# A change to a kernel

A Trainium2 kernel in raw Bass. Each change is traced through the code before it is run; then its result is given, and at the end why.

## The inputs

From the reference program:

~~~python
D_MODEL = 1024
BATCH = 1
SEQ = 512
DEPTH = 1
GRID_W = 64
CTX_LEN = 256
RET_HEADS = 4
RET_DK = 128
RET_DV = 128
RET_CHUNK = 128
GLA_HEADS = 4
GLA_DK = 64
GLA_DV = 128
GLA_RANK = 16
GLA_TAU = 16.0
GLA_CHUNK = 64
RET_WIDTH = RET_HEADS * RET_DV
GLA_WIDTH = GLA_HEADS * GLA_DV
D_MIX = RET_WIDTH + GLA_WIDTH
D_FF = 2816
N_MOD = 9
ROPE_BASE = 10000.0
EPS = 1e-6
IN_WIDTHS = (RET_HEADS * RET_DK, RET_HEADS * RET_DK, RET_WIDTH, RET_WIDTH,
             GLA_HEADS * GLA_DK, GLA_HEADS * GLA_DK, GLA_WIDTH, GLA_WIDTH, GLA_RANK, GLA_RANK)
IN_COLS = sum(IN_WIDTHS)
IN_SPLITS = tuple(int(v) for v in np.cumsum(IN_WIDTHS)[:-1])
N_ATTN_HEADS = 8
HEAD_DIM = 64
ATTN_WIDTH = N_ATTN_HEADS * HEAD_DIM
N_RG_BLOCKS = 8
RG_WIDTH = 512
RG_BLOCK = RG_WIDTH // N_RG_BLOCKS
MIX_WIDTH = ATTN_WIDTH + RG_WIDTH
IN_COLS_2 = 3 * ATTN_WIDTH + 2 * RG_WIDTH
DILATED_PATTERNS = ((128, 1), (512, 4), (2048, 16))
BAND_BLOCK = 64
ROPE_THETA = 10000.0
CONV_WIDTH = 4
RG_C = 8.0
def setup_inputs(seed=0):
    out = dict(first_inputs(seed))
    for name, value in second_inputs(seed + 1).items():
        if name != "x":
            out[name + "_2"] = value
    return out
def setup_inputs(seed=0):
    import zlib
    import numpy as np
    out = dict(_drawn_inputs(seed))
    spreads = {}
    factors = {'norm1_w': 5.843,
     'ret_norm_w': 6.61,
     'gla_norm_w': 6.976,
     'norm3_w': 6.271,
     'rg_a_b_2': 8.0,
     'rg_x_b_2': 8.0,
     'norm_cross_g_2': 8.0,
     'norm_mem_g_2': 6.988,
     'norm_mlp_g_2': 5.491}
    for name, (base, spread) in spreads.items():
        noise = np.random.default_rng([zlib.crc32(name.encode()), seed]).standard_normal(out[name].shape)
        drawn = base * np.exp(spread * noise) if base else spread * noise
        out[name] = jnp.asarray(drawn.astype(out[name].dtype))
    for name, factor in factors.items():
        out[name] = (out[name] * factor).astype(out[name].dtype)
    return out
~~~

## The kernel

This version passes the check below. Parts that the changes do not touch are left out, as marked.

~~~python
import math
from contextlib import ExitStack
import numpy as np
import concourse.bass as bass
from concourse import mybir
P = 128
D = 1024
KC = D // P
LAT, CTX = 512, 256
TOK = LAT + CTX
HALF = TOK // 2
DFF = 2816
# ... lines 13 to 15 left out
DFF2 = 4096
NMOD = 9
EPS = 1e-6
RING = 4
# ... lines 20 to 27 stand in the diff
assert sum(L1_SIZES) == FF
L1_UP = [sum(2 * g + 4 for g in L1_SIZES[:n]) for n in range(len(L1_SIZES))]
L1_DOWN = [L1_UP[n] + 2 * g for n, g in enumerate(L1_SIZES)]
PAIR0 = [sum(L1_SIZES[1:n]) for n in range(len(L1_SIZES))]
# ... lines 32 to 53 left out
N_PANELS = P_MLP + 2 * DFF2 // P
# ... lines 55 to 62 left out
N_VEC = _n
# ... lines 64 to 75 left out
DH = 64
# ... lines 77 to 79 left out
SCORE_BANKS = (0, 1, 6, 7)
# ... lines 81 to 86 left out
LR_COLS = 48
LR_ROWS = 112
# ... lines 89 to 95 left out
def build(nc, x_t, ctx_t, cond, ada_t, vecs, panels, lr_w, gate_w, decays, rope_grid, u_tab, level_masks, diag2, ident_h,
          ada_p, cond_t, mem_t, positions, rope_pp_h, window_bias, rg_w, out):
    f32, f32r, bf16, i32 = mybir.dt.float32, mybir.dt.float32r, mybir.dt.bfloat16, mybir.dt.int32
    ACT, ALU, AX = mybir.ActivationFunctionType, mybir.AluOpType, mybir.AxisListType
    ds = bass.ds
    with ExitStack() as stack:
        KB = 1024
        origin = -(-nc.sbuf_base // 64) * 64
        def at(name, cols, offset, dt=f32, rows=P):
            return nc.alloc_sbuf_tensor_at(name, [rows, cols], dt, offset=origin + offset)
        R_RAW, R_HI, R_LO, R_XL, R_XC, R_H, R_G = 0, 16 * KB, 32 * KB, 48 * KB, 64 * KB, 72 * KB, 120 * KB
        R_TMP, R_ADA, R_VEC = 168 * KB, 180 * KB, 202 * KB
        raw = at("raw", RING * PANEL, R_RAW)
        whi = at("whi", RING * PANEL, R_HI, f32r)
        wlo = at("wlo", RING * PANEL, R_LO, f32r)
        x_lat = at("x_lat", KC * LAT, R_XL)
        x_ctx = at("x_ctx", KC * CTX, R_XC)
        h_hi = at("h_hi", KC * TOK, R_H, f32r)
        h_lo = at("h_lo", KC * TOK, R_H + 24 * KB, f32r)
        g_hi = at("g_hi", KC * TOK, R_G, f32r)
        g_lo = at("g_lo", KC * TOK, R_G + 24 * KB, f32r)
        R_MORE = 207 * KB + 896
        g1_hi = at("g1_hi", 4 * TOK, R_G, f32r)
        g1_lo = at("g1_lo", 4 * TOK, R_G + 12 * KB, f32r)
        h32 = [at(f"h32_{kc}", TOK, R_G + (18 + 6 * (kc % 4) + 3 * (kc // 4)) * KB) for kc in range(KC)]
        t_hi = [at(f"t_hi{j}", 3 * HALF, R_G + 24 * KB + j * 4608, f32r) for j in range(4)]
        t_lo_at = [R_G + 42 * KB] + [R_MORE + j * 4608 for j in range(3)]
        t_lo = [at(f"t_lo{j}", 3 * HALF, t_lo_at[j], f32r) for j in range(4)]
        t32 = [at(f"t32_{j}", 3 * HALF, t_lo_at[j]) for j in range(4)]
        t4 = [at(f"t4_{e}", 2 * HALF, R_TMP + (3 + 6 * e) * KB) for e in range(2)]
        up_b = at("up_b", TOK, R_TMP)
        p7s = at("p7s", HALF, R_TMP + 6 * KB)
# ... lines 128 to 135 stand in the diff
        cond_w = at("cond_w", 32 * KC, R_TMP + 10 * KB + 128)
        ada_prod = at("ada_prod", D, R_ADA + 20 * KB, bf16)
        vec = at("vec", N_VEC, R_VEC)
# ... lines 139 to 146 stand in the diff
        ones_k = at("ones_k", P, R_VEC + 1824)
        lr_raw = at("lr_raw", KC * LR_COLS, R_VEC + 2368)
        gate_sb = [at("gate_sb_f", 256, R_VEC + 3904, rows=LR_ROWS), at("gate_sb_b", 256, R_MORE + 13824, rows=LR_ROWS)]
        ident = at("ident", P, R_VEC + 5440)
        rq = at("rq", HEADS * LAT, R_G)
        rk = at("rk", HEADS * TOK, R_G + 8 * KB)
        rg = at("rg", HEADS * LAT, R_G + 20 * KB)
        gg = at("gg", HEADS * LAT, R_G + 28 * KB)
        gf = at("gf", 2 * TOK, R_G + 36 * KB)
# ... lines 156 to 195 left out
        lsig = at("lsig", 16, R_VEC + 1568)
# ... lines 197 to 231 left out
        rg_h = at("rg_h", 2 * LAT, R_TMP)
        ps = stack.enter_context(nc.psum_tensor("ps", [P, 8 * 512], f32))
        def bank(b, n=512, c0=0):
            return ps[:, b * 512 + c0:b * 512 + c0 + n]
        sems = {}
        def sem(name):
            sems[name] = stack.enter_context(nc.semaphore(name))
            return sems[name]
        raw_ready = [sem(f"raw_ready{s}") for s in range(RING)]
# ... lines 241 to 247 stand in the diff
        condt_loaded, condt_ready, ada_mods = sem("condt_loaded"), sem("condt_ready"), sem("ada_mods")
        act_chain, dve_chain = sem("act_chain"), sem("dve_chain")
        mods_ready = sem("mods_ready")
        silu_done, up_evac, ghi_done, g_ready, down_evac = (sem(n) for n in ("silu_done", "up_evac", "ghi_done", "g_ready", "down_evac"))
        sq_ready, sum_done, stats_ready, root_ready, diag_ready, rstd_ready, xn_ready, hhi_done, h_ready = (
            sem(n) for n in ("sq_ready", "sum_done", "stats_ready", "root_ready", "diag_ready", "rstd_ready", "xn_ready", "hhi_done",
                             "h_ready"))
        out_done = sem("out_done")
        small_loaded = sem("small_loaded")
        mem_loaded, pos_loaded, win2_evac, cs_arg, cs_ready, rope2_done, bias_loaded, rg_loaded, cq_evac = (
            sem(n) for n in ("mem_loaded", "pos_loaded", "win2_evac", "cs_arg", "cs_ready", "rope2_done", "bias_loaded", "rg_loaded", "cq_evac"))
        a_scores, a_max, a_exp, a_prob, a_trans, a_copied, a_values = (
            sem(n) for n in ("a_scores", "a_max", "a_exp", "a_prob", "a_trans", "a_copied", "a_values"))
        rg_conv, rg_gates, rg_sig, rg_la, rg_exp, rg_v, rg_root, rg_hid = (
            sem(n) for n in ("rg_conv", "rg_gates", "rg_sig", "rg_la", "rg_exp", "rg_v", "rg_root", "rg_hid"))
        ls_exp, lsig_ready = sem("ls_exp"), sem("lsig_ready")
        lr_lo_done = sem("lr_lo_done")
        lr_split, lr_pe, lr_act, gate_act, gate_dve = (sem(n) for n in ("lr_split", "lr_pe", "lr_act", "gate_act", "gate_dve"))
        win_evac, rope_loaded, rope_done, u_loaded, masks_loaded = (
            sem(n) for n in ("win_evac", "rope_loaded", "rope_done", "u_loaded", "masks_loaded"))
        decay_made, exp_ready, s_ready, s_evac, pv_done = (sem(n) for n in ("decay_made", "exp_ready", "s_ready", "s_evac", "pv_done"))
        o_ready, o_copied, osq_ready, var_ready, oroot_ready, o_scaled, ohi_done, mix_ready = (
            sem(n) for n in ("o_ready", "o_copied", "osq_ready", "var_ready", "oroot_ready",
                             "o_scaled", "ohi_done", "mix_ready"))
        means_ready, rows_ready = sem("means_ready"), sem("rows_ready")
        mem_squared, mem_summed, mem_stats, mem_root, mem_inverse, mem_hi, mem_ready = (
            sem(n) for n in ("mem_squared", "mem_summed", "mem_stats", "mem_root", "mem_inverse", "mem_hi", "mem_ready"))
        lat_rows, gelu_done = sem("lat_rows"), sem("gelu_done")
        cum_ready, hdiag_ready, spread_ready = sem("cum_ready"), sem("hdiag_ready"), sem("spread_ready")
        rv_copied = sem("rv_copied")
        pair_rows = sem("pair_rows")
        last_ready = sem("last_ready")
        keys_ready = sem("keys_ready")
        h32_done, t_sums, t_rounded, t_ready, t4_rounded, t4_ready = (
            sem(n) for n in ("h32_done", "t_sums", "t_rounded", "t_ready", "t4_rounded", "t4_ready"))
        s_made, s_hi, s_lo, prod_done, seeded, x_silu, b_made, p1_made, g1_rounded, out_half = (
            sem(n) for n in ("s_made", "s_hi", "s_lo", "prod_done", "seeded", "x_silu", "b_made", "p1_made", "g1_rounded", "out_half"))
        qk_copied, v_centred = sem("qk_copied"), sem("v_centred")
        d_ready, x_ready, qk_ready, unit_ready, unit_dve, unit_act, ctx_arg, ctx_exp = (
            sem(n) for n in ("d_ready", "x_ready", "qk_ready", "unit_ready", "unit_dve", "unit_act", "ctx_arg", "ctx_exp"))
# ... lines 288 to 292 left out
        def halves(T):
            return [(0, 0, HALF), (1, HALF, HALF)] if T == TOK else [(0, 0, T)]
# ... lines 295 to 298 left out
        def apart_means():
            return ps[:, :].rearrange("p (t n) -> p t n", n=2 * 512)[:, :, 512:513].rearrange("p t o -> p (t o)")
# ... lines 301 to 308 left out
        def hidden_at(kc, token):
            return kc * TOK + token
        def vcol(name, j=0, n=1):
            return vec[:, VEC_AT[name] + j:VEC_AT[name] + j + n]
# ... lines 313 to 332 left out
        norms = [Norm(0, TOK, (sc(0), sc(1)), (md(0, 0), md(1, 0))),
                 Norm(1, TOK, (sc(2), sc(3)), (md(0, 3), md(1, 3))),
                 Norm(2, LAT, (sc(4),), (md(0, 6),)),
                 Norm(3, LAT, (vc("final_norm_w"),), None, True),
                 Norm(4, LAT, (sc(0),), None),
                 Norm(5, LAT, (vc("norm_cross_g_2"),), None),
# ... lines 339 to 393 left out
        SELF = attention_items(8, aq, ak, av, DH, LAT, 0, 0, 12)
# ... lines 395 to 414 left out
        WIN_BANK = {n: 2 * (first % RING) for n, (_, first, _) in enumerate(WIN)}
# ... lines 416 to 420 left out
        def unit_bank(u, a):
            return 4 * ((u + 1) % 2) + 2 * a
        def scores_of(a):
# ... lines 424 to 447 stand in the diff
                    sp.wait_ge(ada_used, ada_rows(k - ADA_RING + 1))
                sp.dma_start(ada_w[:, j * D:(j + 1) * D], ada_t[k]).then_inc(ada_ready[j], 16)
            def first_panel(p):
                s = p % RING
                if p >= RING:
                    sp.wait_ge(lo_done, p - RING + 1)
                    sp.dma_start(raw[:, s * PANEL:(s + 1) * PANEL], panels[p]).then_inc(raw_ready[s], 16)
# ... lines 455 to 475 left out
            with sp.Fori(P_WIN // RING, N_PANELS // RING) as i:
                for s in range(RING):
                    sp.wait_ge(lo_done, (i - 1) * RING + s + 1)
                    sp.dma_start(raw[:, s * PANEL:(s + 1) * PANEL],
                                 panels[ds(i * RING + s, 1)].rearrange("a p n -> (a p) n")).then_inc(raw_ready[s], 16)
            for kc in range(KC):
                sp.wait_ge(xn_ready, norms[7].xn0 + kc + 1)
                sp.dma_start(out[0, :, kc * LAT:(kc + 1) * LAT], x_lat[:, kc * LAT:(kc + 1) * LAT]).then_inc(out_done, 16)
            sp.wait_ge(out_done, 16 * KC)
        @block.gpsimd
        def _(pool):
            def gla_distances():
                for hp in range(2):
                    pool.wait_ge(cum_ready, hp + 1)
                    pool.wait_ge(panel_done, done(P_WOUT - 1))
                    for u in range(1, TOP + 1):
# ... lines 492 to 497 left out
                        for d in range(2):
                            c = (d if h < P else 2 + d) * LAT
                            src = cum[:, c:c + LAT].rearrange("p (n h) -> p n h", h=2 * h)
# ... lines 501 to 512 left out
            def low_operand(m, j):
# ... lines 514 to 520 left out
                else:
                    ins.then_inc(lo_done, 2)
            low_part(0, 0)
            low_part(1, 1)
            pool.wait_ge(h_ready, KC)
# ... lines 526 to 545 left out
        def _(act):
            chain = [0]
            def link(ins):
                chain[0] += 1
                ins.then_inc(act_chain, 1)
                act.wait_ge(act_chain, chain[0])
            def round_panel(s, turn, p_done=None):
                act.wait_ge(raw_ready[s], turn * 16)
                if p_done is not None:
                    act.wait_ge(panel_done, done(p_done))
                sl = slice(s * PANEL, (s + 1) * PANEL)
                act.activation(whi[:, sl], raw[:, sl], ACT.Copy).then_inc(hi_done, 1)
            def round_ahead(p0, i, c):
                q = p0 + c + 2
# ... lines 560 to 566 stand in the diff
                    act.wait_ge(sum_done, m.n * (KC - 1) + kc - 2)
                buf = act_a[:, 0:TOK] if kc == 0 else squares[kc % 2]
                for xs, n, c0, _ in m.segs():
                    ins = act.activation(buf[:, c0:c0 + n], xs[:, kc * n:(kc + 1) * n], ACT.Square)
                ins.then_inc(sq_ready, 1)
            def scaled_hi(m, kc):
                act.wait_ge(down_evac, x_final(m.n) + kc + 1)
                act.activation(split_of(m)[0][:, kc * LAT:(kc + 1) * LAT], x_lat[:, kc * LAT:(kc + 1) * LAT], ACT.Copy,
                               scale=m.A[0](kc)).then_inc(hhi_done, 1)
            def late_root(m):
                act.wait_ge(stats_ready, m.n + 1)
                act.activation(rms[:, 0:LT], bank(1, LT), ACT.Sqrt, bias=eps_t).then_inc(root_ready, 1)
            def square_both(kc):
# ... lines 580 to 584 left out
                act.activation(scaled, x, ACT.Square, scale=vcol("final_norm_w", kc)).then_inc(sq_ready, 1)
            def memory_squares():
                act.wait_ge(mem_loaded, 16)
                act.activation(mem_sq[:, :], x_ctx[:, :], ACT.Square).then_inc(mem_squared, 1)
            def memory_root():
                act.wait_ge(mem_stats, 1)
                act.activation(mem_rms[:, :], bank(7, 2), ACT.Sqrt, bias=eps_t).then_inc(mem_root, 1)
            def memory_hi():
                for kc in range(KC):
                    act.activation(h_hi[:, KC * LAT + kc * CTX:KC * LAT + (kc + 1) * CTX], x_ctx[:, kc * CTX:(kc + 1) * CTX], ACT.Copy,
                                   scale=vcol("norm_mem_g_2", kc)).then_inc(mem_hi, 1)
            def mix_root():
# ... lines 597 to 600 left out
                act.activation(r_mem[:, :], bank(5, CTX), ACT.Copy).then_inc(lat_rows, 1)
            def norm_parts(m):
                act.wait_ge(stats_ready, m.n + 1)
                act.activation(rms[:, 0:TILES], bank(4, TILES), ACT.Sqrt, bias=eps_t).then_inc(root_ready, 1)
                for j, (_, n, c0, _) in enumerate(m.segs()):
                    for kc in range(KC):
                        act.wait_ge(xn_ready, m.xn0 + j * KC + kc + 1)
                        b = (kc % 2) * TOK + c0
                        act.activation(h_hi[:, m.at(kc, c0):m.at(kc, c0) + n], prod[:, b:b + n], ACT.Identity, bias=m.B[j](kc))\
                            .then_inc(hhi_done, 1)
                    if j == 0:
# ... lines 612 to 630 stand in the diff
                    act.wait_ge(xn_ready, m.xn0 + kc + 1)
                    b = (kc % 2) * TOK
                    for j, (_, n, c0, _) in enumerate(m.segs()):
                        o = h_hi[:, m.at(kc, c0):m.at(kc, c0) + n]
                        if m.B is None:
                            ins = act.activation(o, prod[:, b + c0:b + c0 + n], ACT.Copy)
                        else:
                            ins = act.activation(o, prod[:, b + c0:b + c0 + n], ACT.Identity, bias=m.B[j](kc))
                    ins.then_inc(hhi_done, 1)
                    if m.n == 0:
# ... lines 641 to 648 stand in the diff
                f_per = RING // per_f
                def hidden(i, early=False):
                    for u in range(f_per):
# ... lines 652 to 657 left out
                        if not G["gated"]:
                            act.wait_ge(up_evac, f + 3)
                            act.activation(prod[:, b:b + T], act_a[:, b:b + T], ACT.Square)
                            act.activation(g_hi[:, ds(fo, T)], act_a[:, b:b + T], ACT.Square).then_inc(ghi_done, 1)
# ... lines 662 to 665 left out
                        src, dst = outputs(b0, T), columns_of(act_a, b, T)
                        act.activation(dst, src, ACT.Silu).then_inc(silu_done, 1)
                        act.wait_ge(up_evac, f + 3)
                        act.activation(g_hi[:, ds(fo, T)], prod[:, b:b + T], ACT.Copy).then_inc(ghi_done, 1)
                apart = G["n"] == 0 and G["layer"] == 2
# ... lines 671 to 795 left out
            def head_hi(j):
# ... lines 797 to 799 left out
                src = rg[:, j * LAT:(j + 1) * LAT]
# ... lines 801 to 813 left out
            def gate_unit(n):
# ... lines 815 to 819 left out
                for b in range(2):
                    ins = act.activation(y[:, b * HALF:(b + 1) * HALF], bank(1 + 4 * hp + 2 * b, HALF), ACT.Identity,
                                         bias=vcol(("gla_gate_b_f", "gla_gate_b_b")[d], hp))
# ... lines 823 to 954 left out
            def unit_copy(hp, u):
                for m in (-1,) if u == 2 else (MASKED, TOP - 1, TOP) if u == TOP else ():
# ... lines 957 to 963 left out
                    for a in range(2):
# ... lines 965 to 967 left out
                        elif m == MASKED:
                            c0 = a * TILES * LAT
                            dst = s_gla[:, c0:c0 + LT * (LAT + P)].rearrange("p (t i) -> p t i", t=LT)
                            src = bank(b).rearrange("p (t i) -> p t i", t=LT)
# ... lines 972 to 1065 left out
            def exponential(A, n):
# ... lines 1067 to 1072 left out
                src = row if A is SELF else bank(SCORE_BANKS[n % 4], A["keys"])
# ... lines 1074 to 1120 left out
            def cross_queries():
                for j in range(4):
                    q = P_CQ + j + 2
                    round_panel(q % RING, q // RING + 1, q - RING)
                    if j == 0:
# ... lines 1126 to 1133 stand in the diff
            act.wait_ge(condt_loaded, 16)
# ... lines 1135 to 1140 stand in the diff
            act.wait_ge(cond_loaded, 16)
            act.activation(cond_b[:, :], cond_b[:, :], ACT.Silu).then_inc(cond_ready, 1)
            first_layer()
# ... lines 1144 to 1148 left out
            act.dma_start(x_ctx[:, :], mem_t).then_inc(mem_loaded, 16)
            act.dma_start(pos_i[:, :], positions.partition_broadcast(P)).then_inc(pos_loaded, 16)
# ... lines 1151 to 1183 left out
        def _(dve):
            chain = [0]
            def link(ins):
                chain[0] += 1
                ins.then_inc(dve_chain, 1)
                dve.wait_ge(dve_chain, chain[0])
# ... lines 1190 to 1202 left out
                    link(dve.tensor_tensor(mods[:, c:c + n], mods[:, c:c + n], vcol("ada_b", parts[0] * KC, n), ALU.add))
            def norm_scale(j, row, part, w):
                link(dve.scalar_tensor_tensor(scales[:, j * KC:(j + 1) * KC], mod(row, part), 1.0, vcol(w, 0, KC), ALU.add, ALU.mult))
# ... lines 1206 to 1236 left out
            def scaled_lo(m, kc):
                dve.wait_ge(hhi_done, H_BEFORE[m.n] + kc + 1)
                hi, lo = (a[:, kc * LAT:(kc + 1) * LAT] for a in split_of(m))
                dve.scalar_tensor_tensor(lo, x_lat[:, kc * LAT:(kc + 1) * LAT], m.A[0](kc), hi.bitcast(f32), ALU.mult, ALU.subtract)\
                    .then_inc(h_ready, 1)
            def norm_parts(m):
                token_factors(m)
                dve.wait_ge(rstd_ready, m.spreads + 1)
                for j, (xs, n, c0, _) in enumerate(m.segs()):
                    for kc in range(KC + 1):
# ... lines 1247 to 1250 left out
                        if kc > 0:
# ... lines 1252 to 1256 left out
                            dve.scalar_tensor_tensor(h_lo[:, sl], prod[:, b:b + n], m.B[j](k), h_hi[:, sl].bitcast(f32), ALU.add, ALU.subtract)\
                                .then_inc(h_ready, 1)
                            dve.wait_ge(h_ready, H_BEFORE[m.n] + j * KC + k + 1)
# ... lines 1260 to 1265 left out
            def norm(m):
                if m.n:
                    token_factors(m)
                dve.wait_ge(rstd_ready, m.spreads + 1)
# ... lines 1270 to 1275 stand in the diff
                            o = xs[:, kc * n:(kc + 1) * n] if m.last else prod[:, b + c0:b + c0 + n]
                            ins = dve.scalar_tensor_tensor(o, xs[:, kc * n:(kc + 1) * n], m.A[j](kc), bank(6 + j, n),
                                                           ALU.mult, ALU.mult)
                        ins.then_inc(xn_ready, 1)
                    if kc > 0 and not m.last:
                        k = kc - 1
                        b = (k % 2) * TOK
                        dve.wait_ge(hhi_done, H_BEFORE[m.n] + k + 1)
                        dve.wait_ge(xn_ready, m.xn0 + k + 1)
                        for j, (_, n, c0, _) in enumerate(m.segs()):
                            sl = slice(m.at(k, c0), m.at(k, c0) + n)
                            src = prod[:, b + c0:b + c0 + n]
                            if m.B is None:
                                ins = dve.tensor_tensor(h_lo[:, sl], src, h_hi[:, sl].bitcast(f32), ALU.subtract)
                            else:
                                ins = dve.scalar_tensor_tensor(h_lo[:, sl], src, m.B[j](k), h_hi[:, sl].bitcast(f32),
# ... lines 1292 to 1297 stand in the diff
                dve.wait_ge(mem_squared, 1)
                dve.tensor_reduce(out=mem_sum[:, :], in_=mem_sq[:, :].rearrange("p (k n) -> p n k", k=KC), axis=AX.X, op=ALU.add)\
                    .then_inc(mem_summed, 1)
            def memory_lo():
                for kc in range(KC):
                    dve.wait_ge(mem_hi, kc + 1)
                    sl, src = slice(KC * LAT + kc * CTX, KC * LAT + (kc + 1) * CTX), x_ctx[:, kc * CTX:(kc + 1) * CTX]
                    ins = dve.scalar_tensor_tensor(h_lo[:, sl], src, vcol("norm_mem_g_2", kc), h_hi[:, sl].bitcast(f32), ALU.mult, ALU.subtract)
# ... lines 1306 to 1309 left out
            def final_rows():
                dve.wait_ge(rstd_ready, 5)
                for kc in range(KC):
                    x = x_lat[:, kc * LAT:(kc + 1) * LAT]
                    dve.scalar_tensor_tensor(x, x, vcol("final_norm_w", kc), bank(3), ALU.mult, ALU.mult).then_inc(xn_ready, 1)
            def hidden_up(G):
                T, cols = G["T"], token_cols(G["T"])
                per_f = 2 if G["gated"] else 1
                f_per = RING // per_f
                with dve.Fori(0, G["g"] // f_per) as i:
                    for u in range(f_per):
# ... lines 1321 to 1326 left out
                        if G["gated"]:
                            dve.tensor_tensor(columns_of(prod, b, T), columns_of(act_a, b, T), outputs(4 * u + 2, T), ALU.mult).then_inc(up_evac, 1)
# ... lines 1329 to 1410 left out
                link(dve.tensor_tensor(mods[:, 72 + 24:72 + 40], mods[:, 72 + 24:72 + 40], vcol("ada_b", 24, 16), ALU.add))
# ... lines 1412 to 1483 left out
            def hidden_down(G):
                T = G["T"]
# ... lines 1486 to 1555 left out
            def head_lo(j):
                dve.wait_ge(ohi_done, j + 1)
                sl = slice(j * LAT, (j + 1) * LAT)
                src = rg[:, sl] if j < HEADS else o_pair[j % 2][:, :]
# ... lines 1560 to 1658 left out
            def gla():
# ... lines 1660 to 1680 left out
                def masked(hp, u):
# ... lines 1682 to 1686 left out
                    for a in range(2):
                        c0 = a * TILES * LAT
                        dst = s_gla[:, c0:c0 + LT * (LAT + P)].rearrange("p (t i) -> p t i", t=LT)[:, :, 0:P]
                        src = bank(unit_bank(u, a)).rearrange("p (t i) -> p t i", t=LT)
# ... lines 1691 to 1877 left out
            def rg_scans(c):
# ... lines 1879 to 1889 left out
                sl = slice(c * LAT, (c + 1) * LAT)
                dve.tensor_tensor(ru[:, sl], rg_h[:, 0:LAT], ry[:, sl], ALU.mult).then_inc(rg_hid, 1)
                dve.wait_ge(rg_hid, c + 1)
            def recurrent_lo(c):
                dve.wait_ge(ohi_done, 8 + c + 1)
                sl = slice((4 + c) * LAT, (5 + c) * LAT)
                dve.tensor_tensor(o_lo[:, sl], ru[:, c * LAT:(c + 1) * LAT], o_hi[:, sl].bitcast(f32), ALU.subtract).then_inc(mix_ready, 1)
            dve.sem_inc(up_evac, 2)
# ... lines 1898 to 1917 stand in the diff
            input_projection()
            retention()
            gla()
            residual(P_WOUT, L1_OUTS, 2, norms[2])
            norm(norms[2])
# ... lines 1923 to 1960 left out
        def _(pe):
# ... lines 1962 to 1976 left out
            def first_pair(p0, banks, h_base, cols, at_=h_at, hi=h_hi, lo=h_lo, late=None):
                for c in range(2):
                    pe.wait_ge(lo_done, p0 + c + 1)
                for kc in range(KC):
                    pe.wait_ge(h_ready, h_base + kc + 1)
                    for c in range(2):
                        w = slice(c * PANEL + kc * P, c * PANEL + (kc + 1) * P)
                        for j, (wt, a) in enumerate(((whi, hi), (whi, lo), (wlo, hi))):
                            for b, c0, n in cols:
                                ins = pe.matmul(bank(banks[c] + b, n), wt[:, w], a[:, at_(kc, c0):at_(kc, c0) + n],
                                                start=kc == 0 and j == 0, stop=kc == KC - 1 and j == 2)
                        if kc == KC - 1:
                            ins.then_inc(panel_done, 1)
                    if late is not None and kc == (3 if late.n == 4 else 4):
                        late_stats(late)
            def late_stats(m):
                pe.wait_ge(sum_done, (m.n + 1) * (KC - 1))
                if m.n == 4:
                    for t in range(2 * LT):
                        src = act_a[:, t * P:(t + 1) * P] if t < LT else prod[:, TOK + (t - LT) * P:TOK + (t - LT + 1) * P]
# ... lines 1997 to 2017 left out
            def late_spread(m):
                pe.wait_ge(diag_ready, m.spreads + 1)
                for t in range(LT):
                    ins = spread(bank(3, P, t * P), t)
# ... lines 2022 to 2034 stand in the diff
                    for t in range(LT):
# ... lines 2036 to 2058 stand in the diff
                    if part:
                        pe.wait_ge(lo_done, s + 1)
                    for kc in range(KC):
                        w = slice(s * PANEL + kc * P, s * PANEL + (kc + 1) * P)
                        for j, a in enumerate(acts):
                            for b, c0, n in cols:
                                ins = pe.matmul(bank(2 * s + b, n), wt[:, w], a[:, at_(kc, c0):at_(kc, c0) + n],
                                                start=part == 0 and kc == 0 and j == 0, stop=part == 1 and kc == KC - 1)
                ins.then_inc(panel_done, 1)
            def first_product(m, j):
# ... lines 2069 to 2071 left out
                else:
                    pe.wait_ge(lo_done, p + 2)
# ... lines 2074 to 2109 left out
            def first_down(n):
# ... lines 2111 to 2118 left out
                for d in range(4):
                    pe.wait_ge(lo_done, L1_DOWN[n] + d + 1)
# ... lines 2121 to 2131 left out
                    for e in range(2):
                        for kc in range(g):
                            ins = chunk(d, e, kc)
                        if e == 0:
                            ins.then_inc(out_half, 1)
                        else:
# ... lines 2138 to 2144 stand in the diff
                    if p % 2 == 0:
                        pe.wait_ge(up_evac, p // 2 + 1)
                    panel_product(p % RING, 2 * (p % RING), h_hi, h_lo, cols, at_=hidden_at).then_inc(panel_done, 1)
                first_down(0)
# ... lines 2149 to 2152 left out
            def hidden_up(G, h_base):
                cols = halves(G["T"])
# ... lines 2155 to 2157 left out
                def panel(i, s):
# ... lines 2159 to 2162 left out
                    pe.wait_ge(lo_done, G["p_up"] + i * RING + s + 1)
                    panel_product(s, 2 * s, h_hi, h_lo, cols, at_=at_).then_inc(panel_done, 1)
# ... lines 2165 to 2176 left out
            def hidden_down(G):
                cols = halves(G["T"])
# ... lines 2179 to 2202 left out
            def gate_step(n):
                if n == 2:
                    pe.wait_ge(lr_lo_done, 1)
                    for j, (b, c0, nn) in enumerate(token_cols(TOK)):
                        for kc in range(KC):
                            if j:
                                pe.wait_ge(h_ready, H_BEFORE[1] + KC + kc + 1)
                            both = ((LR_ROWS, h_hi), (LR_COLS, h_lo))
# ... lines 2211 to 2233 left out
            def project(n, b0, last_use):
                kind, first, n_p = WIN[n]
                T = TOK if kind in ("rk", "gk") else LAT
# ... lines 2237 to 2386 left out
            def input_projection2():
# ... lines 2388 to 2391 left out
                for n, (kind, first, n_p) in enumerate(WIN2[2:], 2):
                    cols = token_cols(LAT)
# ... lines 2394 to 2529 left out
            def cross_queries():
                pe.wait_ge(down_evac, x_final(5) + 6)
                first_pair(P_CQ, (0, 2), H_BEFORE[5], token_cols(LAT), hi=c_hi, lo=c_lo, late=norms[5])
                for j in range(2, 4):
                    pe.wait_ge(lo_done, P_CQ + j + 1)
                    panel_product(j, 2 * j, c_hi, c_lo, token_cols(LAT)).then_inc(panel_done, 1)
                pe.wait_ge(cq_evac, 4)
            def cross_output():
                for c in range(RING):
                    pe.wait_ge(lo_done, P_CO + c + 1)
# ... lines 2540 to 2543 left out
            def mixed_part(c, k0, k1):
                if k0 == 0:
                    pe.wait_ge(lo_done, P_WOUT + c + 1)
# ... lines 2547 to 2553 left out
            def residual(p0, o0, a_hi, a_lo, n_k, ready, first=0):
                with pe.Fori(first, KC // RING) as i:
                    for c in range(RING):
                        pe.wait_ge(down_evac, o0 + i * RING + c + RING + 1)
                        pe.wait_ge(lo_done, p0 + i * RING + c + 1)
# ... lines 2559 to 2567 stand in the diff
            retention()
            gla()
            mixed_residual()
            norm(norms[2])
# ... lines 2572 to 2579 left out
            for c in range(1, RING):
                pe.wait_ge(lo_done, P_WOUT2 + c + 1)
# ... lines 2582 to 2613 left out
def window_tables():
# ... lines 2615 to 2619 left out
    bias = np.where(times > 0, np.log(np.maximum(times, 1)) * DH ** 0.5, -1e30)
    bias = bias.reshape(LT, P, LAT).transpose(1, 0, 2).reshape(P, LT * LAT)
    return {"rope_pp_h": pp, "window_bias": bias.astype(np.float32)}
def kernel(**inputs):
# ... lines 2624 to 2630 left out
    vecs = np.zeros((P, N_VEC), np.float32)
# ... lines 2632 to 2636 left out
    panels = np.zeros((N_PANELS, P, PANEL), np.float32)
    at = [0]
# ... lines 2639 to 2672 left out
    for c0 in range(1536, 2048, P):
# ... lines 2674 to 2678 left out
    for c0 in (2304, 2304 + P, 2048, 2048 + P, *range(3072, 3584, P)):
# ... lines 2680 to 2686 left out
    for c0 in range(1536, 2560, P):
        put(w2, 0, KC, c0)
    for c0 in (0, 512):
# ... lines 2690 to 2694 left out
    for c0 in range(0, 512, P):
# ... lines 2696 to 2714 left out
    for z in range(2):
        for g, name in enumerate(("rg_a_w_2", "rg_x_w_2")):
            for n in range(8):
                r = slice(64 * (n % 2), 64 * (n % 2) + 64)
                rg_w[r, z, g, n // 2, r] = a[name][0, z, n]
    cond = np.concatenate([a["c"][0], a["c_ctx"]])
    lr_w, gate_w = np.zeros((P, KC, LR_COLS), np.float32), np.zeros((LR_ROWS, 512), np.float32)
    for d, name in enumerate(("gla_gate_w_f", "gla_gate_w_b")):
# ... lines 2723 to 2729 stand in the diff
        "cond": cond,
        "ada_t": np.ascontiguousarray(a["ada_w"][0].T.reshape(NMOD * KC, P, D)),
        "vecs": vecs,
        "panels": panels,
        "lr_w": lr_w.reshape(P, KC * LR_COLS),
        "gate_w": gate_w,
        "decays": np.concatenate([a["ret_decay_f"][0], a["ret_decay_b"][0]]),
# ... lines 2737 to 2751 left out
~~~

## The check

Each version is built for the chip and then run in the instruction-level simulator with its race detector on. The run must end, and the outputs must be finite and agree with the reference within bounds. A version can fail by a data race, a semaphore race, a deadlock, NaN or inf, wrong values, a read of memory that it has not written, or a refusal by the build. The simulator fills memory that was never written with NaN and refuses most reads of bytes that still belong to an earlier tile. The race detector takes semaphore waits and drains, with what follows from them, as order. Queue order serves between TensorE's matmuls and transposes, except in the row-tile case below; on another engine it does not order a compute instruction's write after an earlier compute instruction's read, whatever the distance. It also counts as data races, when nothing orders them, two engines on one PSUM bank and 32-partition quadrant, reads included; two matmuls from different row tiles of one tiling mode into one bank and quadrant; and two Pool instructions in which different Q7 cores both read or both write the same 16 partitions, the cores being counted from each operand's start partition. A wait on an engine's compute instruction covers its earlier compute instructions. Most reads of SBUF or PSUM bytes last written under another tensor's name are refused, padding included.

## Change 1, to the kernel above

~~~diff
--- before.py
+++ after.py
@@ -20,8 +20,7 @@
 PANEL = KC * P
 ADA_RING = 3
 ADA_PE = 16
-ADA_COLS = ADA_PE * P
-ADA_TILES = ADA_COLS // 512
+ADA_COLS = 2 * P
 ADA_BOTH = 40
 N_FFN = sum(2 * g + KC for g in FF_GROUPS)
 L1_SIZES = (4, 4, 4, 4, 2, 4)
@@ -128,8 +127,9 @@
         s3 = at("s3", 512, R_TMP + 3 * KB)
         act_a = at("act_a", 2 * TOK, R_TMP)
         prod = at("prod", 2 * TOK, R_TMP + 6 * KB)
-        ada_f = [at(f"ada_f{kc}", ADA_COLS, R_H + 8 * kc * KB if kc < 6 else R_G + (24 + 8 * (kc - 6)) * KB) for kc in range(KC)]
-        ada_row = at("ada_row", 512, R_G + 6 * KB)
+        ada_at = (R_MORE, R_H + 6 * KB, R_H + 30 * KB, R_G + 33 * KB, R_H + 15 * KB, R_H + 39 * KB, R_G, R_G + 8 * KB)
+        ada_f = [at(f"ada_f{k}", KC * ADA_COLS, ada_at[k]) for k in range(KC)]
+        ada_row = [at(f"ada_row{b}", ADA_COLS, R_G + (16 + b) * KB) for b in range(2)]
         ada_w = at("ada_w", ADA_RING * D, R_ADA)
         cond_b = at("cond_b", 2 * D, R_ADA + 12 * KB)
         cond_s = at("cond_s", 2 * KC, R_TMP + 10 * KB)
@@ -139,8 +139,8 @@
         mods = at("mods", 2 * NMOD * KC, R_VEC + 800)
         scales = at("scales", 5 * KC, R_VEC + 1408)
         gates = at("gates", 4 * KC, R_VEC + 1664)
-        eps_zero = at("eps_zero", 2, R_VEC + 1792)
-        eps_t, zero_t = eps_zero[:, 0:1], eps_zero[:, 1:2]
+        eps_zero = at("eps_zero", 4, R_VEC + 1792)
+        eps_t, zero_t, row_sel = eps_zero[:, 0:1], eps_zero[:, 1:2], eps_zero[:, 2:4]
         head_rms = at("head_rms", 2 * LT, R_VEC + 2336)
         rms = at("rms", LT + TILES, R_VEC + 5952)
         v_sum = at("v_sum", TILES * HEADS, R_VEC + 4992)
@@ -241,7 +241,9 @@
         hi_done, lo_done, panel_done = sem("hi_done"), sem("lo_done"), sem("panel_done")
         ada_ready = [sem(f"ada_ready{s}") for s in range(ADA_RING)]
         ada_used = sem("ada_used")
-        x_loaded, vec_loaded, cond_loaded, consts = sem("x_loaded"), sem("vec_loaded"), sem("cond_loaded"), sem("consts")
+        x_loaded = [sem("x_loaded0"), sem("x_loaded1")]
+        vec_loaded, cond_loaded, consts = sem("vec_loaded"), sem("cond_loaded"), sem("consts")
+        first_loaded, sel_ready = sem("first_loaded"), sem("sel_ready")
         cond_ready = sem("cond_ready")
         ada_loaded = [sem(f"ada_loaded{kc}") for kc in range(KC)]
         ada_rows_done, ada_copied = sem("ada_rows_done"), sem("ada_copied")
@@ -424,24 +426,23 @@
             return s_gla[:, a * TILES * LAT:(a + 1) * TILES * LAT].rearrange("p (j i) -> p j i", j=TILES)
         @block.sync
         def _(sp):
-            sp.dma_start(x_lat[:, :], x_t).then_inc(x_loaded, 16)
-            sp.dma_start(x_ctx[:, :], ctx_t).then_inc(x_loaded, 16)
-            sp.dma_start(vec[:, :], vecs).then_inc(vec_loaded, 16)
-            sp.dma_start(cond_s[:, :], cond_t).then_inc(condt_loaded, 16)
-            sp.dma_start(lsig[:, 0:8], decays.partition_broadcast(P)).then_inc(small_loaded, 16)
+            for e in range(2):
+                h = slice(e * KC // 2 * LAT, (e + 1) * KC // 2 * LAT)
+                sp.dma_start(x_lat[:, h], x_t[:, h]).then_inc(x_loaded[e], 16)
+                h = slice(e * KC // 2 * CTX, (e + 1) * KC // 2 * CTX)
+                sp.dma_start(x_ctx[:, h], ctx_t[:, h]).then_inc(x_loaded[e], 16)
+            for k in range(KC):
+                sp.dma_start(ada_f[k][:, :], ada_p[k]).then_inc(ada_loaded[k], 16)
+                if k == 1:
+                    for s in range(2):
+                        sp.dma_start(raw[:, s * PANEL:(s + 1) * PANEL], panels[s]).then_inc(raw_ready[s], 16)
+            for s in range(2, RING):
+                sp.dma_start(raw[:, s * PANEL:(s + 1) * PANEL], panels[s]).then_inc(raw_ready[s], 16)
+            sp.dma_start(cond_b[:, :], cond.partition_broadcast(P)).then_inc(cond_loaded, 16)
             sp.dma_start(lr_raw[:, :], lr_w).then_inc(small_loaded, 16)
             for d in range(2):
                 sp.dma_start(gate_sb[d][:, :], gate_w[:, d * 256:(d + 1) * 256]).then_inc(small_loaded, 16)
-            sp.dma_start(ident[:, :], ident_h).then_inc(small_loaded, 16)
             sp.dma_start(rope_pp[:, :], rope_pp_h).then_inc(small_loaded, 16)
-            for kc in range(KC):
-                if kc == KC - 2:
-                    for s in range(2):
-                        sp.dma_start(raw[:, s * PANEL:(s + 1) * PANEL], panels[s]).then_inc(raw_ready[s], 16)
-                sp.dma_start(ada_f[kc][:, :], ada_p[kc]).then_inc(ada_loaded[kc], 16)
-            for s in range(2, RING):
-                sp.dma_start(raw[:, s * PANEL:(s + 1) * PANEL], panels[s]).then_inc(raw_ready[s], 16)
-            sp.dma_start(cond_b[:, :], cond.partition_broadcast(P)).then_inc(cond_loaded, 16)
             def ada_load(k):
                 j = (k - ADA_PE) % ADA_RING
                 if k >= ADA_PE + ADA_RING:
@@ -560,7 +561,7 @@
                 round_panel(q % RING, i + (q // RING + 1), i * RING + (q - RING))
             def square(m, kc):
                 if m.n == 0:
-                    act.wait_ge(x_loaded, 32)
+                    act.wait_ge(x_loaded[kc // (KC // 2)], 32)
                 else:
                     act.wait_ge(down_evac, x_final(m.n) + kc + 1)
                 if kc >= 3:
@@ -612,19 +613,19 @@
                         round_panel((P_WIN + 3) % RING, (P_WIN + 3) // RING + 1, P_WIN - 1)
                         split_gates()
             def split_gates():
-                act.wait_ge(small_loaded, 96)
+                act.wait_ge(small_loaded, 64)
                 raw_parts = lr_raw[:, :].rearrange("p (k c) -> p k c", c=LR_COLS)
                 act.activation(lr_parts[:, :, LR_COLS:64], raw_parts[:, :, 16:32], ACT.Copy)
                 act.activation(lr_parts[:, :, 0:LR_COLS], raw_parts, ACT.Copy).then_inc(lr_split, 1)
             def norm(m):
                 act.wait_ge(stats_ready, m.n + 1)
-                means = apart_means() if m.apart else bank(4, m.T // P)
+                means = apart_means() if m.apart else bank(5, m.T // P, 64)
                 act.activation(rms[:, 0:m.T // P], means, ACT.Sqrt, bias=eps_t).then_inc(root_ready, 1)
                 if m.n == 0:
+                    modulation_row(0)
+                    modulation_row(1)
                     round_panel(0, 1)
                     round_panel(1, 1)
-                    act.wait_ge(ada_rows_done, 1)
-                    act.activation(ada_row[:, :], bank(5), ACT.Copy).then_inc(ada_copied, 1)
                 if m.last:
                     return
                 for kc in range(KC):
@@ -641,8 +642,14 @@
                         for j, (_, n, c0, _) in enumerate(m.segs()):
                             ins = act.activation(h32[kc][:, c0:c0 + n], prod[:, b + c0:b + c0 + n], ACT.Identity, bias=m.B[j](kc))
                         ins.then_inc(h32_done, 1)
-                    if m.n == 0 and kc in (3, 4):
-                        round_panel(kc - 1, 1)
+                    if m.n == 0 and kc + 2 < KC:
+                        modulation_row(kc + 2)
+                if m.n == 0:
+                    round_panel(2, 1)
+                    round_panel(3, 1)
+            def modulation_row(k):
+                act.wait_ge(ada_rows_done, k + 1)
+                act.activation(ada_row[k % 2][:, :], bank(4, ADA_COLS, k % 2 * ADA_COLS), ACT.Copy).then_inc(ada_copied, 1)
             def hidden_up(G):
                 T, cols = G["T"], token_cols(G["T"])
                 per_f = 2 if G["gated"] else 1
@@ -1126,8 +1133,13 @@
                         late_root(norms[5])
                     act.wait_ge(panel_done, done(P_CQ + j))
                     act.activation(aq[:, j * LAT:(j + 1) * LAT], bank(2 * j), ACT.Copy).then_inc(cq_evac, 1)
+            act.dma_start(cond_s[:, :], cond_t).then_inc(condt_loaded, 16)
+            act.dma_start(vec[:, :], vecs).then_inc(vec_loaded, 16)
+            act.dma_start(lsig[:, 0:8], decays.partition_broadcast(P)).then_inc(first_loaded, 16)
+            act.dma_start(ident[:, :], ident_h).then_inc(first_loaded, 16)
+            act.preload_act_table_set("exp_and_others")
             act.wait_ge(vec_loaded, 16)
-            act.wait_ge(small_loaded, 96)
+            act.wait_ge(first_loaded, 32)
             link(act.activation(lsig[:, 8:16], vcol("rg_lambda_2", 0, 8), ACT.Copy))
             link(act.activation(ls_tmp[:, 0:16], lsig[:, :], ACT.Abs))
             act.activation(ls_tmp[:, 0:16], ls_tmp[:, 0:16], ACT.Exp, scale=-1.0).then_inc(ls_exp, 1)
@@ -1135,6 +1147,7 @@
             act.wait_ge(consts, 4)
             act.activation(cond_w[:, :].rearrange("p (k c) -> p k c", c=32)[:, :, 0:2], cond_s[:, :].rearrange("p (k r) -> p k r", r=2),
                            ACT.Silu).then_inc(condt_ready, 1)
+            act.preload_act_table_set("sqrt_and_others")
             for kc in range(KC):
                 square(norms[0], kc)
             norm(norms[0])
@@ -1270,6 +1283,8 @@
                 for kc in range(KC + 1):
                     if kc < KC:
                         b = (kc % 2) * TOK
+                        if m.n == 0:
+                            modulation(kc)
                         if m.n == 0 and kc >= 2:
                             dve.wait_ge(h32_done, kc - 1)
                         for j, (xs, n, c0, _) in enumerate(m.segs()):
@@ -1292,6 +1307,15 @@
                                                                ALU.add, ALU.subtract)
                         ins.then_inc(h_ready, 1)
                         dve.wait_ge(h_ready, H_BEFORE[m.n] + k + 1)
+            def modulation(k):
+                both = mods[:, :].rearrange("p (r m) -> p r m", r=2)
+                bias = vcol("ada_b", 0, 2 * KC)[:, k:k + KC + 1:KC].rearrange("p (o q) -> p o q", o=1).broadcast_to([P, 2, 2])
+                dve.wait_ge(ada_mods, k + 1)
+                dve.tensor_tensor(both[:, :, k:k + KC + 1:KC], bank(5, 4, 4 * k).rearrange("p (q r) -> p r q", r=2), bias, ALU.add)\
+                    .then_inc(mods_ready, 1)
+                dve.wait_ge(mods_ready, k + 1)
+                link(dve.scalar_tensor_tensor(scales[:, 0:2 * KC].rearrange("p (j c) -> p j c", j=2)[:, :, k], both[:, :, KC + k], 1.0,
+                                              vcol("norm1_w", k).broadcast_to([P, 2]), ALU.add, ALU.mult))
             def mix_weights():
                 dve.tensor_tensor(scales[:, 0:KC], vcol("final_norm_w", 0, KC), vcol("norm_mix_g_2", 0, KC), ALU.mult)
             def memory_sums():
@@ -1898,20 +1922,14 @@
             dve.sem_inc(g_ready, 2)
             dve.sem_inc(down_evac, KC)
             dve.wait_ge(vec_loaded, 16)
-            dve.wait_ge(small_loaded, 96)
+            dve.wait_ge(first_loaded, 32)
+            dve.tensor_reduce(out=row_sel, in_=ident[:, :].rearrange("p (j c) -> p c j", c=32)[:, 0:2, :], axis=AX.X, op=ALU.add)\
+                .then_inc(sel_ready, 1)
             log_sigmoids()
             dve.sem_inc(ada_used, 2 * ADA_PE)
             for kc in range(1, KC):
                 add_squares(norms[0], kc)
             token_factors(norms[0])
-            dve.wait_ge(ada_mods, 1)
-            for r in range(2):
-                c = r * NMOD * KC
-                src = bank(4).rearrange("p (q j x) -> p j q x", q=4, j=ADA_TILES)[:, :, :, r]
-                link(dve.tensor_tensor(mods[:, c:c + ADA_PE].rearrange("p (j q) -> p j q", q=4), src,
-                                       vcol("ada_b", 0, ADA_PE).rearrange("p (j q) -> p j q", q=4), ALU.add))
-            norm_scale(0, 0, 1, "norm1_w")
-            norm_scale(1, 1, 1, "norm1_w")
             norm(norms[0])
             first_layer()
             norm_parts(norms[1])
@@ -2022,13 +2040,10 @@
                 ins.then_inc(rstd_ready, 1)
             def spread(out, c):
                 return pe.transpose(out, rms[:, c:c + 1].broadcast_to([P, P]), ident[:, :])
-            def norm(m):
-                if m.n == 0:
-                    pe.wait_ge(consts, 3)
-                    pe.wait_ge(small_loaded, 96)
+            def norm_means(m):
                 pe.wait_ge(sum_done, (m.n + 1) * (KC - 1))
                 for t in range(m.T // P):
-                    out = bank(2 * t + 1, 1) if m.apart else bank(4, 1, t)
+                    out = bank(2 * t + 1, 1) if m.apart else bank(5, 1, 64 + t) if m.n == 0 else bank(4, 1, t)
                     ins = pe.matmul(out, act_a[:, t * P:(t + 1) * P], ones_k[:, 0:1], start=True, stop=not m.apart)
                 if m.apart:
                     pe.wait_ge(sq_ready, (m.n + 1) * KC)
@@ -2036,23 +2051,55 @@
                         ins = pe.matmul(bank(2 * t + 1, 1), squares[(KC - 1) % 2][:, t * P:(t + 1) * P], ones_k[:, 0:1],
                                         start=False, stop=True)
                 ins.then_inc(stats_ready, 1)
+            def norm_spread(m):
                 pe.wait_ge(diag_ready, m.spreads + 1)
                 for t in range(m.T // P):
                     ins = spread(bank(6 + t // LT, P, t % LT * P), t)
                 ins.then_inc(rstd_ready, 1)
-            def first_modulation(k0, k1):
+            def norm(m):
+                norm_means(m)
+                norm_spread(m)
+            def modulation_rows(k):
+                pe.wait_ge(ada_loaded[k], 16)
+                for kc in range(KC):
+                    j = kc % 4
+                    ins = pe.matmul(ps[32 * j:32 * j + 32, 4 * 512 + k % 2 * ADA_COLS:4 * 512 + (k % 2 + 1) * ADA_COLS], cond_w[:, kc * 32:(kc + 1) * 32],
+                                    ada_f[k][:, kc * ADA_COLS:(kc + 1) * ADA_COLS], start=kc < 4, stop=kc >= 4)
+                ins.then_inc(ada_rows_done, 1)
+            def modulation_columns(k):
+                pe.wait_ge(ada_copied, k + 1)
+                if k:
+                    pe.wait_ge(mods_ready, k)
+                for q in range(2):
+                    ins = pe.matmul(bank(5, 2, 4 * k + 2 * q), ada_row[k % 2][:, q * P:(q + 1) * P], row_sel, start=True, stop=True)
+                ins.then_inc(ada_mods, 1)
+            def head():
+                pe.wait_ge(consts, 4)
                 pe.wait_ge(condt_ready, 1)
-                for kc in range(k0, k1):
-                    pe.wait_ge(ada_loaded[kc], 16)
-                    for j in range(ADA_TILES):
-                        ins = pe.matmul(ps[32 * j:32 * j + 32, 5 * 512:6 * 512], cond_w[:, kc * 32:(kc + 1) * 32],
-                                        ada_f[kc][:, j * 512:(j + 1) * 512], start=kc == 0, stop=kc == KC - 1)
-                if k1 == KC:
-                    ins.then_inc(ada_rows_done, 1)
-                    pe.wait_ge(ada_copied, 1)
-                    for q in range(4):
-                        ins = pe.transpose(bank(4, P, q * P), ada_row[:, q * P:(q + 1) * P], ident[:, :])
-                    ins.then_inc(ada_mods, 1)
+                modulation_rows(0)
+                norm_means(norms[0])
+                pe.wait_ge(first_loaded, 32)
+                norm_spread(norms[0])
+                pe.wait_ge(sel_ready, 1)
+                modulation_columns(0)
+                modulation_rows(1)
+                modulation_columns(1)
+                for kc in range(KC):
+                    if kc + 2 < KC:
+                        modulation_rows(kc + 2)
+                    for c in range(2):
+                        if kc == 0:
+                            pe.wait_ge(lo_done, c + 1)
+                        pe.wait_ge(h_ready, kc + 1)
+                        w = slice(c * PANEL + kc * P, c * PANEL + (kc + 1) * P)
+                        for j, (wt, a) in enumerate(((whi, h_hi), (whi, h_lo), (wlo, h_hi))):
+                            for b, c0, n in halves(TOK):
+                                ins = pe.matmul(bank(2 * c + b, n), wt[:, w], a[:, hidden_at(kc, c0):hidden_at(kc, c0) + n],
+                                                start=kc == 0 and j == 0, stop=kc == KC - 1 and j == 2)
+                        if kc == KC - 1:
+                            ins.then_inc(panel_done, 1)
+                        if c == 0 and kc + 2 < KC:
+                            modulation_columns(kc + 2)
             def rounded_first(s, cols, at_):
                 pe.wait_ge(hi_done, s + 1)
                 for part, (wt, acts) in enumerate(((whi, (h_hi, h_lo)), (wlo, (h_hi,)))):
@@ -2138,7 +2185,6 @@
                             ins.then_inc(panel_done, 1)
             def first_layer():
                 cols = halves(TOK)
-                first_pair(0, (0, 2), 0, cols, hidden_at)
                 rounded_first(2, cols, hidden_at)
                 for p in range(3, L1_DOWN[0]):
                     pe.wait_ge(lo_done, p + 1)
@@ -2559,9 +2605,7 @@
                         panel_product(c, 2 * c, a_hi, a_lo, token_cols(LAT), n_k=n_k, ready=ready if c == 0 else None,
                                       at_=merged_at).then_inc(panel_done, 1)
             pe.sem_inc(panel_done, RING)
-            first_modulation(0, KC // 2)
-            norm(norms[0])
-            first_modulation(KC // 2, KC)
+            head()
             first_layer()
             norm(norms[1])
             input_projection()
@@ -2723,7 +2767,8 @@
         lr_w[:, :, 32 * d:32 * d + 16] = w[:, 3584 + 16 * d:3600 + 16 * d].reshape(KC, P, 16).transpose(1, 0, 2)
         for r in (32 * d, 64 + 32 * d):
             gate_w[r:r + 16, 256 * d:256 * d + 256] = a[name][0]
-    ada_p = np.ascontiguousarray(a["ada_w"][0][:, :ADA_COLS].reshape(KC, P, ADA_COLS))
+    ada_p = a["ada_w"][0][:, :ADA_PE * P].reshape(KC, P, 2, KC, P).transpose(3, 1, 0, 2, 4)
+    ada_p = np.ascontiguousarray(ada_p).reshape(KC, P, KC * ADA_COLS)
     arrays = {
         "x_t": feature_major(a["x"][0]),
         "ctx_t": feature_major(a["ctx"][0]),
~~~

### Trace

1. The hunks in order.
 - Constants: `ADA_COLS` goes from 2048 to 256.
 - Buffers: eight `ada_f[k]` of 8 KB at new places, and two `ada_row` of 1 KB at R_G+16/17 KB. `eps_zero` grows to 4 columns, the last two being `row_sel`.
 - Semaphores: `x_loaded` is split in two; `first_loaded` and `sel_ready` are new.
 - sync: loads reordered, with `small_loaded` now covering 4 loads.
 - ACT: per-half x waits, `small_loaded` 64, means in bank 5 column 64, `modulation_row(k)` from bank 4, panels 2 and 3 rounded after the norm loop, four loads moved to ACT, table preloads.
 - DVE: `modulation(k)` inside `norm`, and `row_sel` made from `ident`.
 - PE: `norm` split; `modulation_rows`, `modulation_columns` and `head` are new; `first_pair(0, ...)` is removed.
 - Host: `ada_p` regrouped by output chunk.

2. Load counts. `small_loaded` gets lr_raw, two gate_sb and rope_pp: 4 × 16 = 64, and `split_gates` waits 64. `first_loaded` gets lsig and ident: 32, and all its waits are for 32. `x_loaded[e]` gets two loads: 32, waited as `kc // 4`. These close.

3. `ada_f` places. h_hi slot kc is R_H+3kc KB; h_lo is 24 KB higher.
 - `ada_f1` (R_H+6..14) covers h_hi 2, 3, 4. `ada_f2` (30..38) covers h_lo 2, 3, 4. `ada_f4` (15..23) covers h_hi 5, 6, 7. `ada_f5` (39..47) covers h_lo 5, 6, 7.
 - Slot kc is written after `xn_ready` kc+1, which follows `dve.wait_ge(ada_mods, kc + 1)`, which follows `modulation_rows(kc)` on PE. So `ada_f4` is read before h_hi 5.
 - `ada_f3` (R_G+33..41) covers h32 6 (33..36), 3 (36..39) and 7 (39..42). The earliest is h32[3], written after `ada_mods` 4, thus after rows(3).
 - `ada_f6` and `ada_f7` fill R_G+0..16, `ada_row` 16..18, and h32[0] starts at 18. `ada_f0` ends at R_MORE+8192, below gate_sb_b at +13824. These close.

4. Arithmetic of the rows. With kc from 0 to 7 and j = kc % 4, each quadrant j of bank 4 gets kc = j with start, then kc = j+4. `row_sel` sums `ident` over columns congruent to c mod 32, so it is 1 where p % 32 = c. The second matmul thus adds the four quadrants for r = 0, 1. Output column 4k+2q+r matches `(q r)` in `modulation`. The host transpose gives [k, p, kc, q, n], which matches `kc*256 + q*128`. The values are right as long as cond_w holds.

5. Bank 4 between PE and ACT. Copy 0 finishes before rows(1), because `modulation_columns(0)` waits `ada_copied` 1. Copy 1 finishes before rows(2) through `ada_copied` 2. In the loop columns(kc+2) waits kc+3 before rows(kc+3). Closed.

6. Bank 5. Columns(0) follow `ada_copied` 1, which follows ACT's Sqrt read of column 64. Columns(k) wait `mods_ready` k, so DVE has finished its read k-1. A start clears bits, not data, by the Trainium skill's page "PSUM — Partial Sum Buffer", so earlier columns keep their values. Closed.

7. `ada_row` reuse. `modulation_row(kc+2)` comes after `xn_ready` kc+1, which follows `ada_mods` kc+1, that is columns(kc), the last reader of that buffer. Closed.

8. Deadlock? ACT waits rows 0 and 1 before rounding panels. PE reaches rows(1) after `diag_ready`, `sel_ready` and `ada_copied` 1, none of which needs a panel. At kc=0 PE issues rows(2), then waits `h_ready` 1. DVE gives that in its iteration 1, after modulation(1), whose columns(1) are already done. In the middle, `h_ready` 4 needs modulation(4), and columns(4) were issued at kc=2. At kc=7 nothing is left to modulate. There is no cycle.

9. Lifetime of `cond_w`, whose last reader used to be `first_modulation(KC // 2, KC)`. Its address is `R_TMP + 10 * KB + 128`, 32 × 8 × 4 = 1024 bytes: R_TMP+10368 to 11392. `prod` is `at("prod", 2 * TOK, R_TMP + 6 * KB)`: 6144 bytes, R_TMP+6144 to 12288. Its second half, at b = TOK, starts at R_TMP+9216. Latent columns take 9216..11264 and context columns 11264..12288. So `norm` at kc=1 covers all of cond_w.
 Before the change the DVE waited `ada_mods` 1, signalled after every read of cond_w, before entering `norm`. That protected it.

10. Does anything protect it now? DVE at kc=1 runs `modulation(1)`, which waits `ada_mods` 2, then writes `prod[:, TOK + c0:...]`. On PE, `ada_mods` 2 is signalled by `modulation_columns(1)`. The next PE instruction group is the loop's kc=0: `modulation_rows(2)`, eight matmuls whose stationary operand is `cond_w[:, kc * 32:(kc + 1) * 32]`.
 The only wait in rows(2) is `ada_loaded[2]`, a DMA semaphore. DVE waits for nothing later than columns(1): `h32_done` starts at kc ≥ 2, and the first `hhi_done` wait comes after the kc=1 write. Neither side orders the PE read of cond_w against the DVE write of prod.

11. The later reads are also broken. PE rows(3) comes after `h_ready` 1, which DVE signals in iteration 1 after its kc=1 write. Rows(3) therefore always reads bytes last written under the name prod. If rows(2) runs late, it reads prod's bytes too. The unordered pair of step 10 is nevertheless earlier in the program and exists on every schedule.

12. Remaining places. `row_sel` ends at R_VEC+1808, below ones_k at 1824. The initialisation of `eps_zero` is left out, so its order against `row_sel` cannot be told. Panels 2 and 3 are rounded after the loop, and `rounded_first(2)` waits `hi_done` 3, reached then.

13. Weighing. The fault met first is the PE read of cond_w in `modulation_rows(2)` against the DVE write of prod at kc=1, unordered on every schedule. Rows(3) then reads prod's bytes as cond_w, with certainty, which would show as a refused read if the race were not reported first. The forecast is a data race, with the refused read as the main alternative.

Verdict before the run: it fails with a data race (chance of passing: 4 in 100).

### Result

The version failed with a data race.

~~~text
RaceCondition: Single-core race (core 0)
WRITE(prod_86) without proper synchronization with prior op READ(cond_w_100) which is PE instruction #33, but this WRITE is only synchronized with PE instructions through #32.
Prior Instruction I-7495 :  PE Matmult wait:S[ada_loaded2]>=16 out=[dt.float32@ps_set+2048:[[4096, 32], [1, 256]]] in=[dt.float32@ada_f2_89_set:[[2048, 128], [1, 256]], dt.float32@cond_w_100_set:[[256, 128], [1, 32]]] start_tensor_calc=True stop_tensor_calc=False tile_size=(128, 32) tile_position=(0, 0) 
Current Instruction I-3894 : DVE TensorScalarPtr wait:S[dve_chain]>=24 out=[dt.float32@prod_86_set+768:[[1536, 128], [1, 512]]] in=[dt.float32@x_lat_52_set+512:[[4096, 128], [1, 512]], dt.float32@scales_104_set+1:[[40, 128], [1, 1]], dt.float32@ps_set+3072:[[4096, 128], [1, 512]]] op0=AluOpType.mult reverse0=False op1=AluOpType.mult reverse1=False apply_transpose=False is_tensor_scalar_addr=False is_scalar_tensor_tensor=True is_tensor_tensor_scan=False negate_second_output=False 
~~~

## Trying a fix

Steps 9 and 10 found this. The READ(cond_w_100), PE instruction #33, opens modulation_rows(2); the unordered WRITE(prod_86) at column 768 is the DVE's kc = 1. Later rows need cond_w too, so it must move off prod; ada_prod's second half stays idle until cond_ready.

~~~diff
--- before.py
+++ after.py
@@ -134,5 +134,5 @@
         cond_b = at("cond_b", 2 * D, R_ADA + 12 * KB)
         cond_s = at("cond_s", 2 * KC, R_TMP + 10 * KB)
-        cond_w = at("cond_w", 32 * KC, R_TMP + 10 * KB + 128)
+        cond_w = at("cond_w", 32 * KC, R_ADA + 21 * KB)
         ada_prod = at("ada_prod", D, R_ADA + 20 * KB, bf16)
         vec = at("vec", N_VEC, R_VEC)
~~~

cond_w then takes R_ADA+21 KB to 22 KB, clear of prod, ada_w and cond_b, and ends where vec starts. The products that fill ada_prod need cond_b, and cond_ready follows modulation_row(7), hence every read of cond_w. The risks are a left-out buffer used at the start in that kilobyte, the left-out initialisation of eps_zero against row_sel, and a left-out use of mods_ready. They leave passing more likely than not. Chance of passing: 68 in 100.

The patched version passed the check.

The pass confirms that `cond_w` off `prod` cures the fault without adding a wait or giving up any printed part of the change; the patched version was not run on a chip. That `ada_prod` stays idle until `cond_ready` was a guess at left-out lines, as its first write is not printed; the check accepted the shared bytes. `cond_s` still lies under `prod`, but its read precedes `condt_ready`, which `head` awaits, so it needs no mending.

## Why change 1 failed

The deciding rule comes from the stated check and the message: a wait covers an engine's instructions only up to the one that signals. Before the change, every read of `cond_w` stood ahead of the single `ada_mods` signal that DVE awaited before `norm`. The Trainium skill's architecture overview calls unsynchronised access to one memory a real hazard. On a chip, rows(3) would multiply by normalised activations (not run).

The trace in hindsight. The forecast was right. Steps 9 and 10 decided it: the byte overlap, then the missing order after `ada_mods` 2. Step 11's certain overwrite before `modulation_rows(3)` holds in the code but was not reached; the patched version does not have it, since `cond_w` no longer lies under `prod`. Step 12 left the initialisation of `eps_zero` against `row_sel` open, because those lines are left out; the patched version keeps both and passes, which settles it for the simulator. The same pass supports the closings on banks 4 and 5, the `ada_f` places and the absence of a deadlock.

To carry over. When a change spreads a computation that used to finish before a loop across that loop's trips, recheck the bytes of each of its operands, old ones included, against every scratch buffer the loop writes, and find which wait now follows the last read.
